# A change to a kernel

A Trainium2 kernel in Tile. Each change is traced through the code before it is run; then its result is given, and at the end why.

## The inputs

From the reference program:

~~~python
D_MODEL = 2048
BATCH = 1
SEQ = 256
DEPTH = 1
N_MIXERS = 4
GROUP_WIDTH = D_MODEL // N_MIXERS
N_HEADS_GLA = 4
N_HEADS_GDN = 4
N_POOL_GROUPS = 4
N_HEADS_FOX = 4
HEAD_DIM = GROUP_WIDTH // 4
GLA_KEY_DIM = HEAD_DIM // 2
GLA_GATE_RANK = 16
GLA_GATE_TAU = 16.0
GDN_CONV = 4
POOL_WINDOWS = (2, 4, 8, 16)
POOL_GROUP_DIM = GROUP_WIDTH // N_POOL_GROUPS
CHUNK = 64
FOX_BLOCK = 128
D_FF = 256 * int(math.ceil(8 * D_MODEL / 3 / 256))
FFN_CONV = 3
EPS = 1e-6
IN_SPLITS = (
    N_HEADS_GLA * GLA_KEY_DIM,
    N_HEADS_GLA * GLA_KEY_DIM,
    GROUP_WIDTH,
    GROUP_WIDTH,
    GLA_GATE_RANK,
    3 * GROUP_WIDTH,
    GROUP_WIDTH,
    N_HEADS_GDN,
    N_HEADS_GDN,
    GROUP_WIDTH,
    GROUP_WIDTH,
    GROUP_WIDTH,
    GROUP_WIDTH,
    N_HEADS_FOX,
)
IN_WIDTH = sum(IN_SPLITS)
SPLIT_IDX = tuple(sum(IN_SPLITS[:i + 1]) for i in range(len(IN_SPLITS) - 1))
HEAD_DIM_2 = 64
NSA_HEADS = 16
NSA_KV_HEADS = 2
NSA_HPG = NSA_HEADS // NSA_KV_HEADS
NEG = -1e30
def setup_inputs(seed=0):
    out = dict(first_inputs(seed))
    for name, value in second_inputs(seed + 1).items():
        if name != "x":
            out[name + "_2"] = value
    return out
def setup_inputs(seed=0):
    import zlib
    import numpy as np
    out = dict(_drawn_inputs(seed))
    spreads = {}
    factors = {'gla_w_lr': 3.4,
     'gla_b_lr': 8.0,
     'gla_norm': 4.491,
     'gdn_a_log': 6.163,
     'gdn_norm': 5.134,
     'pool_scale': 3.726,
     'fox_f_bias': 116.848,
     'ffn_conv_b': 8.0,
     'attn_norm_2': 7.218,
     'cmp_pos_k_2': 8.0,
     'sinks_2': 38.136,
     'ffn_norm_2': 41.7,
     'final_norm_2': 22.082,
     'cmp_pos_v_2': 8.0}
    for name, (base, spread) in spreads.items():
        noise = np.random.default_rng([zlib.crc32(name.encode()), seed]).standard_normal(out[name].shape)
        drawn = base * np.exp(spread * noise) if base else spread * noise
        out[name] = jnp.asarray(drawn.astype(out[name].dtype))
    for name, factor in factors.items():
        out[name] = (out[name] * factor).astype(out[name].dtype)
    return out
~~~

## The kernel

This version passes the check below. Parts that the changes do not touch are left out, as marked.

~~~python
import math
from contextlib import ExitStack
import numpy as np
import concourse.bass as bass
import concourse.tile as tile
from concourse import mybir
F32 = mybir.dt.float32
F32R = mybir.dt.float32r
I32 = mybir.dt.int32
U32 = mybir.dt.uint32
AF = mybir.ActivationFunctionType
ALU = mybir.AluOpType
AX = mybir.AxisListType
PSUM = bass.MemoryType.PSUM
DRAM = bass.MemoryType.DRAM
P = 128
T = 256
D = 2048
KT = D // P
DFF = 5632
FFT = DFF // P
FFG = DFF // 512
EPS = 1e-6
NEG = -1e30
NE = 16384
VEC = {}
# ... lines 27 to 33 left out
NVEC = _o
CST = {}
# ... lines 36 to 40 left out
NCST = _o
CSF = {}
# ... lines 43 to 47 left out
NCSF = _o
def lay(w, kq=4):
    k, n = w.shape
    return np.ascontiguousarray(
        w.reshape(k // (P * kq), kq, P, n // 512, 512).transpose(3, 0, 2, 1, 4)
    ).reshape(n // 512, k // (P * kq), P, kq * 512)
def lay_small(w):
    return np.ascontiguousarray(w.reshape(4, 4, P, 128).transpose(0, 2, 1, 3)).reshape(4, P, 512)
def cols(v):
    return np.ascontiguousarray(v).reshape(-1, P).T
def rep(v):
    return np.broadcast_to(np.ascontiguousarray(v).reshape(1, -1), (P, v.size))
def constants():
# ... lines 61 to 63 left out
    parts = {
        "ident": (s == t).astype(f), "ones": np.ones((P, P), f), "triu": (s <= t).astype(f),
        "iota": np.broadcast_to(a[None, :].astype(f), (P, P)),
        "cv0": (s >= 16 * np.arange(7)[None] + 31).astype(f),
        "cv1": (s + 128 >= 16 * np.arange(15)[None] + 31).astype(f),
    }
    cst = np.concatenate([parts[n] for n, _ in _cst_names], axis=1)
    sol = []
    for lv in range(7):
# ... lines 73 to 75 left out
    pinv = [np.broadcast_to((f(1.0) / np.minimum(pos, w).astype(f))[None], (P, 16)) for w in (2, 4, 8, 16)]
    parts = {
        "negM": np.where(s <= t, f(0), f(NEG)), "negS": np.where(t < s, f(0), f(NEG)),
        "negF": np.where(t <= s, f(0), f(NEG)), "sol": np.concatenate(sol, axis=1),
        "pinv": np.concatenate(pinv, axis=1),
    }
    csf = np.concatenate([parts[n] for n, _ in _csf_names], axis=1)
    gm = []
    for lv in range(7):
# ... lines 85 to 97 left out
    oh[32, 1, (dist < 0) | (dist >= 128)] = NEG
    return cst.astype(f), csf.astype(f), csi, oh.reshape(33, 768)
def prep(i):
    f = np.float32
    out = {}
    out["x"] = np.ascontiguousarray(i["x"][0].T.reshape(KT, P, T).transpose(1, 0, 2)).reshape(P, KT * T)
    wm = i["w_mod"][0]
    out["wmod"] = np.ascontiguousarray(wm.T).reshape(96, P, D)
# ... lines 106 to 108 left out
    seg = {n: w[:, o[j]:o[j + 1]] for j, n in enumerate(
        ["gq", "gk", "gv", "gg", "lr", "qkv", "dg", "db", "da", "pu", "fq", "fk", "fv", "ff"])}
    out["win"] = lay(np.concatenate(
        [seg["qkv"], seg["gq"], seg["gk"], seg["gv"], seg["fq"], seg["fk"], seg["fv"], seg["pu"], seg["dg"], seg["gg"]],
        axis=1))
# ... lines 114 to 120 left out
    out["poolw"] = np.ascontiguousarray(i["pool_w"][0].transpose(1, 0, 2)).reshape(P, 512)
    out["wout"] = lay(i["w_out"][0])
    out["wg"] = lay(i["ffn_w_gate"][0])
    out["wu"] = lay(i["ffn_w_up"][0])
# ... lines 125 to 131 left out
    def pairs(q):
        return q.reshape(D, 2, 8, 64).transpose(0, 2, 1, 3).reshape(D, 1024)
    out["win2"] = lay(np.concatenate([kc, vc, ks, kw, pairs(w2[:, :1024]), pairs(w2[:, 1840:2864])], axis=1))
    out["wkb"] = lay_small(kb)
# ... lines 136 to 158 left out
    out["cst"], out["csf"], out["csi"], out["oh"] = constants()
    return {n: np.ascontiguousarray(a) for n, a in out.items()}
class Model:
    def __init__(self, tc, A, out, dbg=None):
        self.tc, self.nc, self.A, self.out = tc, tc.nc, A, out
        self.dbg = dbg
        self.es = ExitStack()
        self.n = 0
        self.bg = []
        self.rate, self.credit = 1, 0
        self.todo_h, self.after = [], []
        self.forder = False
        self.share, self.cnt = 3, 0
        pool = self.pool
        self.cp = pool("const", 1)
        self.wp = pool("weights", 2)
        self.xp = pool("resid", 1)
        self.dp = pool("scratch", 1, space=DRAM)
        self.pp = self.pool("psum", 8, space=PSUM)
        self.consts()
    def pool(self, name, bufs, es=None, **kw):
        return (es or self.es).enter_context(self.tc.tile_pool(name=name, bufs=bufs, **kw))
    def t(self, pool, shape, dt=F32, tag=None, bufs=None):
        self.n += 1
        kw = {}
        if bufs is not None:
            kw["bufs"] = bufs
        return pool.tile(list(shape), dt, name=f"t{self.n}", tag=tag or f"t{self.n}", **kw)
    def show(self, name, ap):
        if self.dbg is not None:
            self.dbg(self, name, ap)
    def consts(self):
        nc = self.nc
        self.X = self.t(self.xp, [P, KT, T], tag="A")
        xv = self.A["x"].rearrange("p (k t) -> p k t", k=KT)
        self.vec = self.t(self.cp, [P, NVEC])
        nc.scalar.dma_start(self.vec, self.A["vec"])
# ... lines 196 to 212 left out
        nc.vector.tensor_scalar_mul(self.nsink, self.v("sinks"), -1.0)
        self.mod = self.t(self.cp, [P, 96])
        self.am = self.t(self.cp, [P, 32])
    def v(self, name, j=0, n=None):
        o, w = VEC[name]
        return self.vec[:, o + j:o + j + (w if n is None else n)]
    def c(self, name):
        o, w = CST[name]
        return self.cst[:, o:o + w]
    def raw(self, ap, n=2048):
        r = self.t(self.wp, [P, 2048], F32, tag="raw", bufs=3)
        self.nc.sync.dma_start(r[:, :n], ap)
        return r
    def unit(self, ap, n=2048, half=1024):
        nc = self.nc
        self.credit += self.rate
        while self.credit >= 1:
            self.credit -= 1
            if self.bg:
                self.bg.pop(0)()
        r = self.raw(ap, n)
        parts = []
        for o in range(0, n, half):
            w = min(half, n - o)
            h = self.t(self.wp, [P, 1024], F32R, tag="wh", bufs=3)
            l = self.t(self.wp, [P, 1024], F32R, tag="wl", bufs=3)
            nc.scalar.activation(h[:, :w], r[:, o:o + w], AF.Copy)
            self.cnt += 1
            eng = nc.gpsimd if self.share and self.cnt % self.share == 0 else nc.vector
            eng.tensor_sub(l[:, :w], r[:, o:o + w], h[:, :w].bitcast(F32))
            parts.append((h, l))
        return parts
    @staticmethod
    def at(parts, o, w, half=1024):
        h, l = parts[o // half]
        o %= half
        return h[:, o:o + w], l[:, o:o + w]
    def mm3(self, ps, wh, wl, xh, xl, start, stop):
        mm = self.nc.tensor.matmul
        mm(ps, wh, xh, start=start, stop=False, skip_group_check=True)
        mm(ps, wh, xl, start=False, stop=False, skip_group_check=True)
        mm(ps, wl, xh, start=False, stop=stop, skip_group_check=True)
    def bank(self, main=False):
        return self.t(self.pp, [P, 512], F32, tag="main" if main else "bank", bufs=3 if main else 5)
    def banks(self):
        return [self.bank(True), self.bank(True)]
    def all_banks(self):
        return [self.bank(j < 3) for j in range(8)]
    def fm_part(self, bk, hl, XH, XL, kts, first, last, major=False):
        todo = [(j, kt, f) for j, kt in enumerate(kts) for f in range(4)]
        if major or last and not first and self.forder:
            todo.sort(key=lambda x: x[2])
        for j, kt, f in todo:
            self.mm3(bk[f // 2][:, (f % 2) * T:(f % 2) * T + T], *self.at(hl, j * 512 + f * P, P),
                     XH[:, kt], XL[:, kt], first and j == 0 and f % 2 == 0, last and j == len(kts) - 1)
    def small_part(self, ps, hl, XH, XL, kts, first, last):
        for j, kt in enumerate(kts):
            self.mm3(ps, *self.at(hl, j * P, P), XH[:, kt], XL[:, kt], first and j == 0, last and j == len(kts) - 1)
    def tm_part(self, bk, hl, XH, XL, kts, first, last, major=False, n=512):
        todo = [(j, kt, tt) for j, kt in enumerate(kts) for tt in range(2)]
        if major:
            todo.sort(key=lambda x: x[2])
        for j, kt, tt in todo:
            h, l = self.at(hl, j * n, n, 2 * n)
            ts_ = slice(tt * P, tt * P + P)
            self.mm3(bk[tt][:, :n], XH[:, kt, ts_], XL[:, kt, ts_], h, l,
                     first and j == 0, last and j == len(kts) - 1)
    def fm_group(self, wap, XH, XL, nq=4):
        bk = self.banks()
        for q in range(nq):
            self.next_h()
            self.fm_part(bk, self.unit(wap[q]), XH, XL, range(4 * q, 4 * q + 4), q == 0, q == nq - 1)
        return bk
    def tm_group(self, wap, XH, XL, n=512):
        bk = self.banks()
        for q in range(4):
            self.tm_part(bk, self.unit(wap[q], 4 * n, 2 * n), XH, XL, range(4 * q, 4 * q + 4), q == 0, q == 3, n=n)
        return bk
    def rsqrt(self, out, ps, scale):
        nc = self.nc
        nc.scalar.activation(out, ps, AF.Ln, bias=self.eps, scale=scale)
        nc.scalar.activation(out, out, AF.Exp, scale=-0.5)
    def warm(self, src):
        w = self.t(self.hp, [P, 1], tag="warm", bufs=2)
        self.nc.scalar.activation(w, src, AF.Abs)
        self.nc.scalar.activation(w, w, AF.Ln, bias=1.0)
    def split(self, h, l, src):
        self.nc.scalar.activation(h, src, AF.Copy)
        self.nc.vector.tensor_sub(l, src, h.bitcast(F32))
    def colsum(self, acc, n, *more):
        ps = self.bank()
        for i, a in enumerate((acc,) + more):
            self.nc.tensor.matmul(ps[:, :n], self.ones, a, start=i == 0, stop=i == len(more))
        return ps[:, :n]
    def log1p(self, pool, e, shape, tag):
        nc = self.nc
        s = self.t(pool, shape, tag=tag + "s")
        z = self.t(pool, shape, tag=tag + "z")
        q = self.t(pool, shape, tag=tag + "q")
        nc.vector.tensor_scalar_add(q, e, 2.0)
        nc.vector.reciprocal(q, q)
# ... lines 314 to 316 left out
        for k in (13, 11, 9, 7, 5, 3):
            nc.vector.scalar_tensor_tensor(q, q, 1.0 / k, z, ALU.add, ALU.mult)
        nc.vector.scalar_tensor_tensor(q, q, 1.0, s, ALU.add, ALU.mult)
        nc.vector.tensor_scalar_mul(q, q, 2.0)
        return q
    def gemv(self, f):
        nc = self.nc
        two = self.t(self.gp, [P, 1], tag="gtwo")
        for q in range(2):
            s = slice(1024 * q, 1024 * q + 1024)
            r = self.t(self.gp, [P, 1024], F32, tag="graw")
            if self.after:
                nc.vector.tensor_copy(r[:, 0:1], self.after.pop())
            self.gq.dma_start(r, self.A["wmod"][f, :, s])
            init, dst = (self.v("bmod", f, 1), two) if q == 0 else (two, self.mod[:, f:f + 1])
            nc.vector.tensor_tensor_reduce(r, r, self.cb[:, s], 1.0, init, ALU.mult, ALU.add, dst)
    def make_h(self, k, rstd, mul, add=None):
        nc = self.nc
        h = self.t(self.hp, [P, T], tag="hraw", bufs=2)
        nc.vector.scalar_tensor_tensor(h, self.X[:, k], mul, rstd, ALU.mult, ALU.mult)
        if add is None:
            nc.scalar.activation(self.XH[:, k], h, AF.Copy)
            nc.vector.tensor_sub(self.XL[:, k], h, self.XH[:, k].bitcast(F32))
        else:
            nc.scalar.activation(self.XH[:, k], h, AF.Identity, bias=add)
            nc.vector.scalar_tensor_tensor(self.XL[:, k], h, add, self.XH[:, k].bitcast(F32), ALU.add, ALU.subtract)
    def plan_h(self, rstd, mul, add=None):
        self.forder = False
        self.todo_h = [lambda q=q: [self.make_h(k, rstd, mul(k), add(k) if add else None) for k in range(4 * q, 4 * q + 4)]
                       for q in range(4)]
    def next_h(self):
        if self.todo_h:
            self.todo_h.pop(0)()
    def new_h(self):
        self.XH = self.t(self.hp, [P, KT, T], F32R, tag="XH")
        self.XL = self.t(self.hp, [P, KT, T], F32R, tag="XL")
    def sumsq(self, acc, k, scale=1.0, keep=None):
        nc = self.nc
        if keep is not None:
            s = self.t(keep, [P, T], tag="sqk", bufs=8)
            nc.scalar.activation(s, self.X[:, k], AF.Square, scale=scale)
            return s
        if k == 0:
            nc.scalar.activation(acc, self.X[:, k], AF.Square, scale=scale)
        else:
            s = self.t(self.hp, [P, T], tag="hraw", bufs=2)
            nc.scalar.activation(s, self.X[:, k], AF.Square, scale=scale)
            nc.vector.tensor_add(acc, acc, s)
    def front(self):
        nc, A = self.nc, self.A
        es = ExitStack()
        self.hp = self.pool("hidden", 1)
        esM = ExitStack()
        ps = self.bank()[:, :T]
        for k in range(KT):
            sq = self.t(self.hp, [P, T], tag="hraw", bufs=2)
            nc.scalar.activation(sq, self.X[:, k], AF.Square)
            nc.tensor.matmul(ps, self.ones, sq, start=k == 0, stop=k == KT - 1)
        rstd = self.t(self.hp, [P, 2, T], tag="rstd")[:, 0]
        self.rsqrt(rstd, ps, 1.0 / D)
        self.new_h()
        part = self.pool("part", 1, es)
        GQ, GK = self.t(part, [P, 2, T]), self.t(part, [P, 2, T])
        GV, FV = self.t(part, [P, 2, 512]), self.t(part, [P, 2, 512])
        FQ, FK = self.X[:, 0:4], self.X[:, 4:8]
        esA1 = ExitStack()
        self.gp = self.pool("gemv0", 10, esA1)
        self.gq = nc.gpsimd
        bk = self.all_banks()
        b3, bk = bk[:2], bk[2:]
        XH, XL = self.XH, self.XL
        def half(g, lo, b, major=True):
            for q in (lo, lo + 1):
                f = self.tm_part if g in (4, 7) else self.fm_part
                f(b, self.unit(A["win"][g, q]), XH, XL, range(4 * q, 4 * q + 4), q == lo, q == lo + 1, major)
        dest = {3: (GQ, GK), 4: (GV[:, 0], GV[:, 1]), 5: (FQ[:, 0:2], FQ[:, 2:4]), 6: (FK[:, 0:2], FK[:, 2:4]),
                7: (FV[:, 0], FV[:, 1])}
        def keep(g, b):
            for i in range(2):
                nc.scalar.activation(dest[g][i], b[i], AF.Copy, scale=0.125 if (g, i) == (3, 0) else 1.0)
        def rest(g):
            b = self.banks()
            half(g, 2, b, False)
            for i in range(2):
                d = dest[g][i]
                ps = b[i] if len(d.shape) == 2 else b[i].rearrange("p (a t) -> p a t", a=2)
                if (g, i) == (3, 0):
                    nc.vector.scalar_tensor_tensor(d, ps, 0.125, d, ALU.mult, ALU.add)
                else:
                    nc.vector.tensor_add(d, ps, d)
        for j in range(4):
            kts = range(4 * j, 4 * j + 4)
            for k in kts:
                self.gemv(16 + k)
                self.gemv(k)
                nc.vector.scalar_tensor_tensor(self.am[:, k:k + 1], self.mod[:, 16 + k:17 + k], 1.0,
                                               self.v("nmix", k, 1), ALU.add, ALU.mult)
                self.make_h(k, rstd, self.am[:, k:k + 1], self.mod[:, k:k + 1])
            if j < 2:
                self.fm_part(b3, self.unit(A["win"][3, j]), XH, XL, kts, j == 0, j == 1, True)
            if j == 1:
                keep(3, b3)
            for g in range(3):
                self.fm_part(bk[2 * g:2 * g + 2], self.unit(A["win"][g, j]), XH, XL, kts, j == 0, j == 3)
            for g in (4, 5, 6, 7) if j == 1 else ():
                b = self.banks()
                half(g, 0, b)
                keep(g, b)
        self.Y = self.X
        esA1.close()
        self.gq = nc.sync
        self.gp = self.pool("gemv", 2, es)
        self.mp = self.pool("mix", 1, esM)
        self.csf = self.t(self.mp, [P, NCSF])
        nc.scalar.dma_start(self.csf, A["csf"])
        self.csi = self.t(self.mp, [P, 1024], I32)
        nc.scalar.dma_start(self.csi, A["csi"])
        wlr = self.t(self.mp, [16, 256])
        nc.scalar.dma_start(wlr, A["wlr"])
        poolw = self.t(self.mp, [P, 4, P])
        nc.scalar.dma_start(poolw, A["poolw"].rearrange("p (g d) -> p g d", g=4))
        sm = self.bank()[:, :T]
        for j in range(4):
            self.small_part(sm, self.unit(A["wsm"][j], 512), self.XH, self.XL, range(4 * j, 4 * j + 4), j == 0, j == 3)
        SM = self.t(self.mp, [P, T])
        nc.scalar.activation(SM, sm, AF.Copy)
        QK = self.t(self.mp, [P, 8, T], tag="gqk")
        V = self.t(self.mp, [P, 4, T], tag="gv4")
        for i in range(12):
            ps = bk[i // 2][:, (i % 2) * T:(i % 2) * T + T]
            w = [self.v("gconv", 12 * j + i, 1) for j in range(4)]
            y = QK[:, i] if i < 8 else V[:, i - 8]
            nc.scalar.activation(y, ps, AF.Copy, scale=w[3])
            for s in range(1, 4):
                nc.vector.scalar_tensor_tensor(y[:, s:], ps[:, :T - s], w[3 - s], y[:, s:], ALU.mult, ALU.add)
            nc.scalar.activation(y, y, AF.Silu)
        self.bg = [lambda f=f: self.gemv(f) for i in (2, 4, 3) for f in range(16 * i, 16 * i + 16)]
        self.rate = 2
        self.small(SM)
        self.gdn(QK, V)
        for g in (5, 6, 7):
            rest(g)
        self.fox(FQ, FK, FV)
        for g in (3, 4):
            rest(g)
        self.gla(SM, wlr, GQ, GK, GV)
        g = self.fm_group(A["win"][8], XH, XL)
        PU = self.t(self.mp, [P, 4, T], tag="gbv")
        for b in range(2):
            nc.scalar.activation(PU[:, 2 * b:2 * b + 2], g[b], AF.Copy)
        self.poolmix(PU, poolw)
        for gi, O in ((9, self.OD), (10, self.OG)):
            g = self.fm_group(A["win"][gi], XH, XL)
            for b in range(2):
                sg = self.t(self.mp, [P, 2, T], tag="g_U", bufs=2)
                nc.scalar.activation(sg, g[b], AF.Silu)
                nc.vector.tensor_mul(O[:, 2 * b:2 * b + 2], sg, O[:, 2 * b:2 * b + 2])
        self.show("Y", self.Y)
        esM.close()
        xb = self.pool("xold", 1, es)
        X = self.t(xb, [P, KT, T])
        nc.sync.dma_start(X, A["x"].rearrange("p (k t) -> p k t", k=KT))
        self.new_h()
        for q in (2, 3, 1, 0):
            s, y = slice(4 * q, 4 * q + 4), (8, 12, 4, 0)[q]
            self.split(self.XH[:, s], self.XL[:, s], self.Y[:, y:y + 4])
        self.X = self.t(self.xp, [P, KT, T], tag="A")
        kept = []
        acc = self.t(self.hp, [P, T], tag="acc")
        for qs in ((2, 3), (1, 0)):
            for fg in range(4):
                bk = self.banks()
                self.forder = fg == 3 and qs[0] != 2
                for n, q in enumerate(qs):
                    self.fm_part(bk, self.unit(A["wout"][fg, q]), self.XH, self.XL, range(4 * q, 4 * q + 4), n == 0, n == 1)
                for f in range(4):
                    k = 4 * fg + f
                    dst, src = (X, X) if qs[0] == 2 else (self.X, X)
                    nc.vector.scalar_tensor_tensor(dst[:, k], bk[f // 2][:, (f % 2) * T:(f % 2) * T + T],
                                                   self.mod[:, 32 + k:33 + k], src[:, k], ALU.mult, ALU.add)
                    if qs[0] != 2:
                        kept.append(self.sumsq(acc, k, keep=xb if fg == 3 else None))
                if qs[0] != 2 and fg == 1:
                    self.warm(self.X[:, 7, 0:1])
        while self.bg:
            self.bg.pop(0)()
        nc.vector.scalar_tensor_tensor(self.am[:, 16:32], self.mod[:, 64:80], 1.0, self.v("nffn"), ALU.add, ALU.mult)
        ps = self.colsum(acc, T, *kept[12:])
        rstd = self.t(self.hp, [P, 2, T], tag="rstd")[:, 0]
        self.rsqrt(rstd, ps, 1.0 / D)
        self.new_h()
        self.plan_h(rstd, lambda k: self.am[:, 16 + k:17 + k], lambda k: self.mod[:, 48 + k:49 + k])
        self.show("X2", self.X)
        es.close()
    def small(self, SM):
        nc, mp = self.nc, self.mp
        ps = self.bank()
        for tt in range(2):
            nc.tensor.transpose(ps[:, tt * P:tt * P + P], SM[:, tt * P:tt * P + P], self.ident)
        S = self.t(mp, [P, 4, P], tag="g_L", bufs=2)[:, 0:2]
        nc.scalar.activation(S, ps[:, :256], AF.Copy)
        self.beta = self.t(mp, [P, 2, 4])
        nc.scalar.activation(self.beta, S[:, :, 32:36], AF.Exp, scale=-1.0)
        nc.vector.tensor_scalar_add(self.beta, self.beta, 1.0)
        nc.vector.reciprocal(self.beta, self.beta)
        z = self.t(mp, [P, 2, 2, 4])
        for k, n in ((0, "dtb"), (1, "fbias")):
            nc.vector.tensor_tensor(z[:, :, k], S[:, :, 64 + 32 * k:68 + 32 * k],
                                    self.v(n)[:, None, :].to_broadcast([P, 2, 4]), ALU.add)
        e = self.t(mp, [P, 2, 2, 4])
        nc.scalar.activation(e, z, AF.Abs)
        nc.scalar.activation(e, e, AF.Exp, scale=-1.0)
        l = self.log1p(mp, e, [P, 2, 2, 4], "sl")
        na = self.t(mp, [P, 4])
        nc.scalar.activation(na, self.v("alog"), AF.Exp)
        nc.vector.tensor_scalar_mul(na, na, -1.0)
        self.g = self.t(mp, [P, 2, 4])
        nc.vector.scalar_tensor_tensor(self.g, z[:, :, 0], 0.0, l[:, :, 0], ALU.max, ALU.add)
        nc.vector.tensor_tensor(self.g, self.g, na[:, None, :].to_broadcast([P, 2, 4]), ALU.mult)
        self.f = self.t(mp, [P, 2, 4])
        nc.vector.scalar_tensor_tensor(self.f, z[:, :, 1], 0.0, l[:, :, 1], ALU.min, ALU.subtract)
    def rows(self, col, n):
        ps = self.bank()
        for h in range(n):
            self.nc.tensor.transpose(ps[:, h * P:h * P + P], col[:, h:h + 1].to_broadcast([P, P]), self.ident)
        return ps
    def headnorm(self, ps, dst, wcol, tt):
        nc, mp = self.nc, self.mp
        sq = self.t(mp, [P, 512], tag="g_P", bufs=2)
        nc.scalar.activation(sq, ps, AF.Square)
        s = self.colsum(sq, 512)
        r = self.t(mp, [P, 512], tag="g_T", bufs=2)
        self.rsqrt(r, s, 1.0 / P)
        v = lambda a: a.rearrange("p (h t) -> p h t", h=4)
        nc.vector.scalar_tensor_tensor(dst[:, :, tt * P:tt * P + P], v(ps), wcol, v(r), ALU.mult, ALU.mult)
    def gdn(self, Y, V):
        nc, mp = self.nc, self.mp
# ... lines 554 to 559 left out
        for i in range(4):
# ... lines 561 to 566 left out
            nc.vector.scalar_tensor_tensor(Y[:, 2 * i:2 * i + 2], Y[:, 2 * i:2 * i + 2], P ** -0.5 if i < 2 else 1.0, rv,
                                           ALU.mult, ALU.mult)
        Q, K = Y[:, 0:4], Y[:, 4:8]
        ps = new()
# ... lines 571 to 575 left out
        nb = self.t(mp, [P, 4])
        nc.vector.scalar_tensor_tensor(nb, eg, -1.0, self.beta[:, 1], ALU.mult, ALU.mult)
        BV = self.t(mp, [P, 2, 4, P], tag="gbv")
        for c in range(2):
            cs = slice(c * P, c * P + P)
            ps = new()
            for h in range(4):
# ... lines 583 to 585 left out
        AT = self.t(mp, [P, 2, 4, P], tag="gv4")
        QE = self.t(mp, [P, 4, P], tag="g_qe")
        kd = self.t(mp, [P, 4])
        gl = self.t(mp, [P, 4])
        U = []
        for c in range(2):
            cs = slice(c * P, c * P + P)
            gr = self.rows(gc[:, c], 4)
            grv = v4(gr)
# ... lines 595 to 614 left out
            L = self.t(mp, [P, 4, P], tag="g_L", bufs=2)
# ... lines 616 to 621 left out
        ps = new()
# ... lines 623 to 625 left out
        ps = new()
        for h in range(4):
            ti.transpose(ps[:, h * P:h * P + P], K[:, h, 0:P], self.ident)
        KD = self.t(mp, [P, 4, P], tag="g_dt")
        for h in range(4):
            nc.scalar.activation(KD[:, h], ps[:, h * P:h * P + P], AF.Copy, scale=kd[:, h:h + 1])
        ps = new()
        for h in range(4):
            ti.matmul(ps[:, h * P:h * P + P], KD[:, h], u0[:, h], start=True, stop=True)
        S = self.t(mp, [P, 4, P], tag="g_ds")
        nc.scalar.activation(S, ps, AF.Copy)
        ps = new()
# ... lines 638 to 642 left out
        ps = new()
# ... lines 644 to 648 left out
        ps = new()
# ... lines 650 to 652 left out
        ps = new()
# ... lines 654 to 657 left out
    def inverse(self, L):
# ... lines 659 to 663 left out
        U = self.t(mp, [P, 4, P], tag="g_U", bufs=2)
        Ti = self.t(mp, [P, 4, P], tag="g_T", bufs=2)
        M = self.t(mp, [P, 4, P], tag="g_M", bufs=2)
        nc.vector.tensor_mul(M, L, sol(0))
        ps = new()
# ... lines 669 to 672 left out
        for lv in range(1, 7):
            M = self.t(mp, [P, 4, P], tag="g_M", bufs=2)
# ... lines 675 to 690 left out
    def gla(self, SM, wlr, Q, K, V):
# ... lines 692 to 694 left out
        ps = new()
        for tt in range(2):
# ... lines 697 to 706 left out
        ps = new()
# ... lines 708 to 714 left out
        ATT = self.t(mp, [P, 2, 4, P], tag="l_att")
        nc.vector.memset(ATT, 0.0)
        CR = self.t(mp, [P, 2, 2, P], tag="g_er")
        def scores(ke, qe, st):
            ps = [new(), new()]
            for n, (p, s0, t0) in enumerate(st):
                for a in range(2):
                    r = slice(64 * a, 64 * a + 64)
                    ti.matmul(ps[a][:, n * P:n * P + P], ke[r, p * T + s0 * P:p * T + s0 * P + P],
                              qe[r, p * T + t0 * P:p * T + t0 * P + P], start=True, stop=True)
            return ps
        for lv in range(9):
            if lv == 7:
                ke, qe = Kf, Qf
            else:
                B = 2 << lv
                E = self.t(mp, [P, 512], tag="g_M", bufs=2)
# ... lines 732 to 756 left out
        for tt in range(2):
            ps = new()
            for h in range(4):
                o, hs = ps[:, h * P:h * P + P], slice(h * P, h * P + P)
                ti.matmul(o, V[:, tt, hs], ATT[:, h % 2, 2 * (h // 2) + tt], start=True, stop=tt == 0)
                if tt:
                    ti.matmul(o, V[:, 0, hs], CR[:, h % 2, h // 2], start=False, stop=True)
            self.headnorm(ps, self.OG, self.v("glan"), tt)
        self.show("OG", self.OG)
    def fox(self, Q, K, V):
        nc, mp, ti = self.nc, self.mp, self.nc.tensor
        new = lambda: self.bank()
        ps = new()
        ti.matmul(ps[:, 0:4], self.c("triu"), self.f[:, 0], start=True, stop=True)
        ti.matmul(ps[:, 4:8], self.c("triu"), self.f[:, 1], start=True, stop=False)
        ti.matmul(ps[:, 4:8], self.ones, self.f[:, 0], start=False, stop=True)
        F = self.t(mp, [P, 8])
        nF = self.t(mp, [P, 8])
        nc.vector.tensor_copy(F, ps[:, 0:8])
        nc.vector.tensor_scalar_mul(nF, ps[:, 0:8], -1.0)
        FR = self.t(mp, [P, 4, 2, P], tag="l_att")
# ... lines 778 to 781 left out
        for h in range(4):
            PT = self.t(mp, [P, 4, P], tag="g_L", bufs=2)
            pst = new()
            for tt in range(2):
# ... lines 786 to 788 left out
                B = self.t(mp, [P, 512], tag="g_T", bufs=2)
                Ft = F[:, 4 * tt + h:4 * tt + h + 1]
                if tt:
                    nc.vector.tensor_scalar_add(B[:, :P], FR[:, h, 0], Ft)
                nc.vector.scalar_tensor_tensor(B[:, tt * P:n], FR[:, h, tt], Ft, negF, ALU.add, ALU.add)
                nc.vector.scalar_tensor_tensor(B[:, :n], ps[:, :n], P ** -0.5, B[:, :n], ALU.mult, ALU.add)
                m = self.t(mp, [P, 1], tag="f_m", bufs=4)
                nc.vector.tensor_reduce(m, B[:, :n], AX.X, ALU.max, negate=True)
# ... lines 797 to 804 left out
            ps = new()
            hs = slice(h * P, h * P + P)
            ti.matmul(ps[:, 0:P], V[:, 0, hs], PT[:, 0], start=True, stop=True)
            ti.matmul(ps[:, P:T], V[:, 0, hs], PT[:, 1], start=True, stop=False)
            ti.matmul(ps[:, P:T], V[:, 1, hs], PT[:, 2], start=False, stop=True)
            nc.scalar.activation(self.Y[:, h], ps[:, :T], AF.Copy)
    def poolmix(self, Uu, poolw):
        nc, mp, ti = self.nc, self.mp, self.nc.tensor
        for g in range(4):
# ... lines 814 to 821 left out
            d = self.t(mp, [P, 512], tag="g_M", bufs=2)[:, :T]
            nc.vector.tensor_mul(d[:, :16], a[:, :16], self.csf[:, o:o + 16])
            nc.vector.tensor_sub(d[:, :16], d[:, :16], Uu[:, g, :16])
            nc.vector.scalar_tensor_tensor(d[:, 16:], a[:, 16:], 0.5 ** (g + 1), Uu[:, g, 16:], ALU.mult, ALU.subtract)
            ps = self.bank()
            ti.matmul(ps[:, :T], poolw[:, g], d, start=True, stop=True)
            nc.scalar.activation(self.Y[:, 4 + g], ps[:, :T], AF.Copy, scale=self.v("pscale", g, 1))
    def ffn(self):
        nc, A = self.nc, self.A
        es = ExitStack()
        fp = self.pool("ffn", 2, es)
        self.gp = self.pool("gemv", 3, es)
        self.share = 0
        blocks = [(0, 3), (3, 6), (6, 9), (9, 11)]
        acc = self.t(self.hp, [P, T], tag="acc")
        acc2 = self.t(fp, [P, T], tag="acc2", bufs=1)
        pend = None
        kept = []
        def down(b, AH, AL, last):
            g0, g1 = blocks[b]
            for fg in range(4):
                bk = self.banks()
                self.forder = fg == 3 and last
                for q in range(g0, g1):
                    self.fm_part(bk, self.unit(A["wd"][fg, q]), AH, AL, range(4 * (q - g0), 4 * (q - g0) + 4),
                                 q == g0, q == g1 - 1)
                for f in range(4):
                    k = 4 * fg + f
                    nc.vector.scalar_tensor_tensor(self.X[:, k], bk[f // 2][:, (f % 2) * T:(f % 2) * T + T],
                                                   self.mod[:, 80 + k:81 + k], self.X[:, k], ALU.mult, ALU.add)
                    if last:
                        kp = fp if fg == 3 else None
                        kept.append((self.sumsq(acc, k, keep=kp), self.sumsq(acc2, k, scale=self.v("nfin", k, 1), keep=kp)))
                if last and fg == 1:
                    self.warm(self.X[:, 7, 0:1])
        for b, (g0, g1) in enumerate(blocks):
            AH = self.t(fp, [P, 12, T], F32R, tag="AH")
            AL = self.t(fp, [P, 12, T], F32R, tag="AL")
            for g in range(g0, g1):
                pg = self.fm_group(A["wg"][g], self.XH, self.XL)
                gs = self.t(fp, [P, 4, T], tag="gs")
                for f in range(4):
# ... lines 864 to 867 left out
                    for s in (1, 2):
                        nc.vector.scalar_tensor_tensor(gs[:, f, s:], ps[:, :T - s], w[2 - s], gs[:, f, s:], ALU.mult, ALU.add)
                    nc.scalar.activation(gs[:, f], gs[:, f], AF.Silu)
                pu = self.fm_group(A["wu"][g], self.XH, self.XL)
                for h in range(2):
                    a = gs[:, 2 * h:2 * h + 2]
                    nc.vector.tensor_mul(a, a, pu[h].rearrange("p (a t) -> p a t", a=2))
                    o = 4 * (g - g0) + 2 * h
                    self.split(AH[:, o:o + 2], AL[:, o:o + 2], a)
                if g == 0:
                    self.after = [AL[:, 0, 0:1].bitcast(F32)] * 3
                    self.bg = [lambda f=f: self.gemv(f) for f in range(80, 96)]
                    self.rate = 0.35
            if b == 1:
                self.relative(fp, AL[0:1, 11, 0:1].bitcast(F32))
            if pend:
                down(*pend, False)
            pend = (b, AH, AL)
        down(*pend, True)
        kept = kept[12:]
        ps = self.colsum(acc, T, *(a for a, _ in kept))
        ps2 = self.bank()[:, :T]
        for i, a in enumerate([acc2] + [b for _, b in kept]):
            nc.tensor.matmul(ps2, self.ones, a, start=i == 0, stop=False)
        for i, a in enumerate([acc] + [a for a, _ in kept]):
            nc.tensor.matmul(ps2, self.epsm, a, start=False, stop=i == 4)
        r = self.t(self.hp, [P, 2, T], tag="rstd")
        nc.scalar.activation(r[:, 0], ps2, AF.Ln, bias=self.eps2, scale=1.0 / D)
        nc.scalar.activation(r[:, 1], ps, AF.Ln, bias=self.eps, scale=1.0 / D)
        nc.scalar.activation(r, r, AF.Exp, scale=-0.5)
        self.new_h()
        self.plan_h(r[:, 0], lambda k: self.wan[:, k:k + 1])
        self.r3 = r[:, 1]
        es.close()
    def relative(self, pool, after):
        nc = self.nc
        rel = self.t(pool, [33, 32], bufs=1)
        nc.vector.tensor_copy(rel[0:1, 0:1], after)
        nc.gpsimd.dma_start(rel, self.A["rel"])
        oh = self.t(pool, [33, 2, 384], bufs=1)
        nc.gpsimd.dma_start(oh, self.A["oh"].rearrange("b (a x) -> b a x", a=2))
        relD = self.t(self.dp, [32, 384])
        self.relR = self.t(self.dp, [32, P, 384])
        for a in range(2):
            ps = self.bank()
            nc.tensor.matmul(ps[0:16, :384], rel[:, 16 * a:16 * a + 16], oh[:, a], start=True, stop=True)
            row = self.t(pool, [16, 384], tag="relrow", bufs=1)
            nc.scalar.activation(row, ps[0:16, :384], AF.Copy)
            h = slice(16 * a, 16 * a + 16)
            nc.gpsimd.dma_start(relD[h], row)
            nc.gpsimd.dma_start(self.relR[h], relD[h][:, None, :].to_broadcast([16, P, 384]))
    def bias_pair(self, a, i):
        b = self.t(self.ap, [P, 2, T], tag="bias", bufs=3)
        rv = self.relR[:, :, :]
        src = bass.AP(tensor=rv.tensor, offset=rv.offset + (16 * a + i) * P * 384 + 127,
                      ap=[[383, P], [8 * P * 384, 2], [1, T]])
        self.nc.gpsimd.dma_start(b, src)
        return b
    def attention(self):
        nc, A, ti = self.nc, self.A, self.nc.tensor
        es = ExitStack()
        ap = self.pool("att", 1, es)
        self.ap = ap
        new = self.bank
        XH, XL = self.XH, self.XL
        w2c = self.t(ap, [P, 192])
        nc.gpsimd.dma_start(w2c, A["w2c"])
        bk = self.banks()
        kbp = self.bank(True)
# ... lines 937 to 943 left out
        KCV = self.t(ap, [P, 2, T])
        nc.scalar.activation(KCV, bk[0], AF.Copy)
        KS = self.t(ap, [P, 3, T])
# ... lines 947 to 949 left out
        def q_group(gi):
            qb = self.fm_group(A["win2"][1 + gi], XH, XL)
            Q = self.t(ap, [P, 4, T], tag="q", bufs=2)
            for b in range(2):
                nc.scalar.activation(Q[:, 2 * b:2 * b + 2], qb[b], AF.Copy, scale=0.125)
            return Q
        g = self.tm_group(A["wtm"], XH, XL, 432)
        VV = self.t(ap, [P, 2, 384])
        GT = self.t(ap, [P, 2, 48])
        for tt in range(2):
# ... lines 960 to 963 left out
        SW = self.t(ap, [P, 2, T])
        nc.gpsimd.dma_start(SW[0:64], KCV[64:128])
        nc.gpsimd.dma_start(SW[64:128], KCV[0:64])
        KCC = self.t(ap, [P, 16])
        VCC = self.t(ap, [16, 2, 64])
        Q0 = q_group(0)
        for a in range(2):
            KP = self.t(ap, [P, 16, 30], tag="kp", bufs=2)
# ... lines 972 to 996 left out
        def heads(gi, Q):
            for j in range(4):
                i = 4 * (gi % 2) + j
                bias = self.bias_pair(gi // 2, i)
                O = self.t(ap, [P, 2, P], tag="otm", bufs=2)
# ... lines 1002 to 1010 left out
        kept = []
        def project(qs, last):
            for q in qs:
                s = slice(4 * q, 4 * q + 4)
# ... lines 1015 to 1038 left out
        ps = self.colsum(acc, T, *kept[12:])
        rstd = self.t(self.hp, [P, 2, T], tag="rstd")[:, 0]
# ... lines 1041 to 1045 left out
    def logits(self, out, m, ps, bias, init=3e38):
        self.nc.vector.tensor_tensor_reduce(out, ps, bias, -1.0, init, ALU.add, ALU.min, m)
    def nsa_pair(self, q, KS, KCC, VV, VCC, gates, bias, O):
        nc, ap, ti, new = self.nc, self.ap, self.nc.tensor, self.bank
        rows = [slice(0, 64), slice(64, 128)]
        ps = [[new(), new()] for _ in range(2)]
        for tt in range(2):
# ... lines 1053 to 1063 left out
        B = []
# ... lines 1065 to 1118 left out
    def swa_pair(self, q, KS, VV, bias, O, i):
        nc, ap, ti, new = self.nc, self.ap, self.nc.tensor, self.bank
        rows = [slice(0, 64), slice(64, 128)]
        ps = [new(), new()]
# ... lines 1123 to 1129 left out
        B = []
# ... lines 1131 to 1158 left out
    def peer(self):
        nc, A, ti = self.nc, self.A, self.nc.tensor
# ... lines 1161 to 1165 left out
        XH, XL = self.XH, self.XL
        sub = self.t(sp, [P, 2, P])
        nc.gpsimd.dma_start(sub, A["subk"].rearrange("p (a n) -> p a n", a=2))
        GE = self.t(self.dp, [32, P, 4 * T])
        GD = self.t(self.dp, [8, P, P, 32])
        E1 = self.t(sp, [P, 2, 8, 16])
        E2 = self.t(sp, [P, 2, 8, 16])
        GG = self.t(sp, [P, 2, 8, 16])
        def scores(g):
            qb = self.fm_group(A["wq"][g], XH, XL)
            Q = self.t(sp, [P, 4, T], tag="q", bufs=1)
            for b in range(2):
                nc.scalar.activation(Q[:, 2 * b:2 * b + 2], qb[b], AF.Copy)
            for tt in range(2):
# ... lines 1180 to 1182 left out
                S = self.t(sp, [P, 4, P], tag="s", bufs=4)
# ... lines 1184 to 1186 left out
        ET = self.t(sp, [P, 3, T])
        GH = self.t(sp, [P, 2, T], F32R)
        def turn():
            for j, src in enumerate((E1, E2, GG)):
                ps = new()
                for tt in range(2):
                    ti.transpose(ps[:, tt * P:tt * P + P], src[:, tt].rearrange("p h k -> p (h k)"), self.ident)
                nc.scalar.activation(ET[:, j], ps[:, :T], AF.Copy)
            self.split(GH[:, 0], GH[:, 1], ET[:, 2])
        iota = self.c("iota")
        GB = [None]
        XT = self.t(ep, [P, 2, D])
        def residual(tt, c):
            ps = new()
            for j in range(4):
                ti.transpose(ps[:, j * P:j * P + P], self.X[:, 4 * c + j, tt * P:tt * P + P], self.ident)
            nc.scalar.activation(XT[:, tt, 512 * c:512 * c + 512], ps, AF.Copy)
# ... lines 1204 to 1222 left out
        self.rate = 0.34
# ... lines 1224 to 1243 left out
        bk = self.all_banks()
        def rows(hl, WH, WL, e, first, last, tts=(0, 1), cs=range(4)):
            for tt in tts:
                t = slice(tt * P, tt * P + P)
                for c in cs:
                    self.mm3(bk[4 * tt + c], WH[:, e, t], WL[:, e, t], *self.at(hl, c * 512, 512), first, last)
        for g in range(32):
# ... lines 1251 to 1254 left out
            WH = self.t(vp, [P, 4, T], F32R, tag="gwh")
            WL = self.t(vp, [P, 4, T], F32R, tag="gwl")
# ... lines 1257 to 1279 left out
        for tt in range(2):
# ... lines 1281 to 1303 left out
    def select(self, S, E1, E2, GG, g, tt, a):
        nc, sp = self.nc, self.sp
        V = self.t(sp, [P, 2, 16], tag="sv", bufs=2)
        I = self.t(sp, [P, 2, 16], U32, tag="si", bufs=2)
        If = self.t(sp, [P, 2, 16], tag="sif", bufs=2)
# ... lines 1309 to 1312 left out
        C = self.t(sp, [P, 16, 16], tag="sc", bufs=2)
# ... lines 1314 to 1320 left out
        G = GG[:, tt, h]
# ... lines 1322 to 1328 left out
        M = self.t(sp, [P, 2, 16, 16], tag="sm", bufs=1)
# ... lines 1330 to 1336 left out
    def top16(self, s, v, i):
        nc = self.nc
        nc.vector.max(v[:, 0:8], s)
        nc.vector.max_index(i[:, 0:8], v[:, 0:8], s)
        nc.vector.match_replace(s, v[:, 0:8], s, -3e38)
        nc.vector.max(v[:, 8:16], s)
        nc.vector.max_index(i[:, 8:16], v[:, 8:16], s)
    def close(self):
        self.es.close()
def model_kernel(tc, A, out):
    m = Model(tc, A, out)
    m.front()
    m.ffn()
    m.attention()
    m.peer()
    m.close()
def kernel(**inputs):
# ... lines 1354 to 1356 left out
    arrays, A = {}, {}
    for name, a in prep({n: np.asarray(v) for n, v in inputs.items()}).items():
        arrays[f"in_{name}"] = a
        A[name] = nc.dram_tensor(f"in_{name}", a.shape, mybir.dt.from_np(a.dtype), kind="ExternalInput").ap()
    out = nc.dram_tensor("out_0", (T, D), F32, kind="ExternalOutput").ap()
# ... lines 1362 to 1366 left out
~~~

## The check

Each version is built for the chip and then run in the instruction-level simulator with its race detector on. The run must end, and the outputs must be finite and agree with the reference within bounds. A version can fail by a data race, a semaphore race, a deadlock, NaN or inf, wrong values, a read of memory that it has not written, or a refusal by the build. The simulator fills memory that was never written with NaN and refuses most reads of bytes that still belong to an earlier tile. Tile gives a tile its slot at its first write; tiles of one tag take their slots in the order in which the code first writes them, while other ready work may be reordered; a deadlock over slots is found when the kernel is built.

## Change 1, to the kernel above

~~~diff
--- before.py
+++ after.py
@@ -168,7 +168,6 @@
         self.rate, self.credit = 1, 0
         self.todo_h, self.after = [], []
         self.forder = False
-        self.share, self.cnt = 3, 0
         pool = self.pool
         self.cp = pool("const", 1)
         self.wp = pool("weights", 2)
@@ -223,7 +222,7 @@
         r = self.t(self.wp, [P, 2048], F32, tag="raw", bufs=3)
         self.nc.sync.dma_start(r[:, :n], ap)
         return r
-    def unit(self, ap, n=2048, half=1024):
+    def unit(self, ap, n=2048, half=1024, whole=False):
         nc = self.nc
         self.credit += self.rate
         while self.credit >= 1:
@@ -231,27 +230,36 @@
             if self.bg:
                 self.bg.pop(0)()
         r = self.raw(ap, n)
+        if whole:
+            return r
         parts = []
         for o in range(0, n, half):
             w = min(half, n - o)
             h = self.t(self.wp, [P, 1024], F32R, tag="wh", bufs=3)
             l = self.t(self.wp, [P, 1024], F32R, tag="wl", bufs=3)
             nc.scalar.activation(h[:, :w], r[:, o:o + w], AF.Copy)
-            self.cnt += 1
-            eng = nc.gpsimd if self.share and self.cnt % self.share == 0 else nc.vector
-            eng.tensor_sub(l[:, :w], r[:, o:o + w], h[:, :w].bitcast(F32))
+            nc.vector.tensor_sub(l[:, :w], r[:, o:o + w], h[:, :w].bitcast(F32))
             parts.append((h, l))
         return parts
     @staticmethod
     def at(parts, o, w, half=1024):
+        if not isinstance(parts, list):
+            return parts[:, o:o + w], None
         h, l = parts[o // half]
         o %= half
         return h[:, o:o + w], l[:, o:o + w]
     def mm3(self, ps, wh, wl, xh, xl, start, stop):
         mm = self.nc.tensor.matmul
+        if wl is None or xl is None:
+            mm(ps, wh, xh, start=start, stop=stop, skip_group_check=True)
+            return
         mm(ps, wh, xh, start=start, stop=False, skip_group_check=True)
         mm(ps, wh, xl, start=False, stop=False, skip_group_check=True)
         mm(ps, wl, xh, start=False, stop=stop, skip_group_check=True)
+    def act(self, hl, XH, XL, kt, ts=slice(None)):
+        if isinstance(hl, list):
+            return XH[:, kt, ts], XL[:, kt, ts]
+        return self.XF[kt][:, ts], None
     def bank(self, main=False):
         return self.t(self.pp, [P, 512], F32, tag="main" if main else "bank", bufs=3 if main else 5)
     def banks(self):
@@ -264,10 +272,10 @@
             todo.sort(key=lambda x: x[2])
         for j, kt, f in todo:
             self.mm3(bk[f // 2][:, (f % 2) * T:(f % 2) * T + T], *self.at(hl, j * 512 + f * P, P),
-                     XH[:, kt], XL[:, kt], first and j == 0 and f % 2 == 0, last and j == len(kts) - 1)
+                     *self.act(hl, XH, XL, kt), first and j == 0 and f % 2 == 0, last and j == len(kts) - 1)
     def small_part(self, ps, hl, XH, XL, kts, first, last):
         for j, kt in enumerate(kts):
-            self.mm3(ps, *self.at(hl, j * P, P), XH[:, kt], XL[:, kt], first and j == 0, last and j == len(kts) - 1)
+            self.mm3(ps, *self.at(hl, j * P, P), *self.act(hl, XH, XL, kt), first and j == 0, last and j == len(kts) - 1)
     def tm_part(self, bk, hl, XH, XL, kts, first, last, major=False, n=512):
         todo = [(j, kt, tt) for j, kt in enumerate(kts) for tt in range(2)]
         if major:
@@ -275,7 +283,7 @@
         for j, kt, tt in todo:
             h, l = self.at(hl, j * n, n, 2 * n)
             ts_ = slice(tt * P, tt * P + P)
-            self.mm3(bk[tt][:, :n], XH[:, kt, ts_], XL[:, kt, ts_], h, l,
+            self.mm3(bk[tt][:, :n], *self.act(hl, XH, XL, kt, ts_), h, l,
                      first and j == 0, last and j == len(kts) - 1)
     def fm_group(self, wap, XH, XL, nq=4):
         bk = self.banks()
@@ -340,6 +348,13 @@
         else:
             nc.scalar.activation(self.XH[:, k], h, AF.Identity, bias=add)
             nc.vector.scalar_tensor_tensor(self.XL[:, k], h, add, self.XH[:, k].bitcast(F32), ALU.add, ALU.subtract)
+    def make_whole(self, k, rstd, mul, add):
+        nc = self.nc
+        x = self.XF[k]
+        nc.vector.scalar_tensor_tensor(x, self.X[:, k], mul, rstd, ALU.mult, ALU.mult)
+        nc.vector.tensor_scalar_add(x, x, add)
+        nc.scalar.activation(self.XH[:, k], x, AF.Copy)
+        nc.vector.tensor_sub(self.XL[:, k], x, self.XH[:, k].bitcast(F32))
     def plan_h(self, rstd, mul, add=None):
         self.forder = False
         self.todo_h = [lambda q=q: [self.make_h(k, rstd, mul(k), add(k) if add else None) for k in range(4 * q, 4 * q + 4)]
@@ -376,6 +391,9 @@
         self.rsqrt(rstd, ps, 1.0 / D)
         self.new_h()
         part = self.pool("part", 1, es)
+        esF = ExitStack()
+        XF = self.t(self.pool("whole", 1, esF), [P, KT, T])
+        self.XF = [XF[:, k] for k in range(KT)]
         GQ, GK = self.t(part, [P, 2, T]), self.t(part, [P, 2, T])
         GV, FV = self.t(part, [P, 2, 512]), self.t(part, [P, 2, 512])
         FQ, FK = self.X[:, 0:4], self.X[:, 4:8]
@@ -388,7 +406,7 @@
         def half(g, lo, b, major=True):
             for q in (lo, lo + 1):
                 f = self.tm_part if g in (4, 7) else self.fm_part
-                f(b, self.unit(A["win"][g, q]), XH, XL, range(4 * q, 4 * q + 4), q == lo, q == lo + 1, major)
+                f(b, self.unit(A["win"][g, q], whole=lo == 0), XH, XL, range(4 * q, 4 * q + 4), q == lo, q == lo + 1, major)
         dest = {3: (GQ, GK), 4: (GV[:, 0], GV[:, 1]), 5: (FQ[:, 0:2], FQ[:, 2:4]), 6: (FK[:, 0:2], FK[:, 2:4]),
                 7: (FV[:, 0], FV[:, 1])}
         def keep(g, b):
@@ -411,19 +429,20 @@
                 self.gemv(k)
                 nc.vector.scalar_tensor_tensor(self.am[:, k:k + 1], self.mod[:, 16 + k:17 + k], 1.0,
                                                self.v("nmix", k, 1), ALU.add, ALU.mult)
-                self.make_h(k, rstd, self.am[:, k:k + 1], self.mod[:, k:k + 1])
+                self.make_whole(k, rstd, self.am[:, k:k + 1], self.mod[:, k:k + 1])
             if j < 2:
-                self.fm_part(b3, self.unit(A["win"][3, j]), XH, XL, kts, j == 0, j == 1, True)
+                self.fm_part(b3, self.unit(A["win"][3, j], whole=True), XH, XL, kts, j == 0, j == 1, True)
             if j == 1:
                 keep(3, b3)
             for g in range(3):
-                self.fm_part(bk[2 * g:2 * g + 2], self.unit(A["win"][g, j]), XH, XL, kts, j == 0, j == 3)
+                self.fm_part(bk[2 * g:2 * g + 2], self.unit(A["win"][g, j], whole=True), XH, XL, kts, j == 0, j == 3)
             for g in (4, 5, 6, 7) if j == 1 else ():
                 b = self.banks()
                 half(g, 0, b)
                 keep(g, b)
         self.Y = self.X
         esA1.close()
+        esF.close()
         self.gq = nc.sync
         self.gp = self.pool("gemv", 2, es)
         self.mp = self.pool("mix", 1, esM)
@@ -451,7 +470,7 @@
                 nc.vector.scalar_tensor_tensor(y[:, s:], ps[:, :T - s], w[3 - s], y[:, s:], ALU.mult, ALU.add)
             nc.scalar.activation(y, y, AF.Silu)
         self.bg = [lambda f=f: self.gemv(f) for i in (2, 4, 3) for f in range(16 * i, 16 * i + 16)]
-        self.rate = 2
+        self.rate = 1.25
         self.small(SM)
         self.gdn(QK, V)
         for g in (5, 6, 7):
@@ -476,10 +495,11 @@
         xb = self.pool("xold", 1, es)
         X = self.t(xb, [P, KT, T])
         nc.sync.dma_start(X, A["x"].rearrange("p (k t) -> p k t", k=KT))
-        self.new_h()
+        XF = self.t(xb, [P, KT, T])
+        self.XF = [XF[:, k] for k in range(KT)]
         for q in (2, 3, 1, 0):
-            s, y = slice(4 * q, 4 * q + 4), (8, 12, 4, 0)[q]
-            self.split(self.XH[:, s], self.XL[:, s], self.Y[:, y:y + 4])
+            y = (8, 12, 4, 0)[q]
+            nc.scalar.activation(XF[:, 4 * q:4 * q + 4], self.Y[:, y:y + 4], AF.Copy)
         self.X = self.t(self.xp, [P, KT, T], tag="A")
         kept = []
         acc = self.t(self.hp, [P, T], tag="acc")
@@ -488,7 +508,7 @@
                 bk = self.banks()
                 self.forder = fg == 3 and qs[0] != 2
                 for n, q in enumerate(qs):
-                    self.fm_part(bk, self.unit(A["wout"][fg, q]), self.XH, self.XL, range(4 * q, 4 * q + 4), n == 0, n == 1)
+                    self.fm_part(bk, self.unit(A["wout"][fg, q], whole=True), None, None, range(4 * q, 4 * q + 4), n == 0, n == 1)
                 for f in range(4):
                     k = 4 * fg + f
                     dst, src = (X, X) if qs[0] == 2 else (self.X, X)
@@ -831,7 +851,6 @@
         es = ExitStack()
         fp = self.pool("ffn", 2, es)
         self.gp = self.pool("gemv", 3, es)
-        self.share = 0
         blocks = [(0, 3), (3, 6), (6, 9), (9, 11)]
         acc = self.t(self.hp, [P, T], tag="acc")
         acc2 = self.t(fp, [P, T], tag="acc2", bufs=1)
~~~

### Trace

**Step 1. The hunks in order.**
1. `__init__`: `self.share, self.cnt` removed.
2. `unit`: new `whole` argument returns the `raw` tile (F32, tag "raw", 3 slots); the low-part subtract is always on VectorE.
3. `at`, `mm3`, new `act`: a non-list gives one matmul on F32 operands.
4. `fm_part`, `small_part`, `tm_part`: activations come through `act`.
5. New `make_whole`: writes `XF[k]`, `XH[:, k]`, `XL[:, k]`.
6. `front`: pool "whole" holding `XF` [P, 16, 256]; `half` uses whole tiles when `lo == 0`; the j loop uses whole tiles; `esF.close()`.
7. `rate` 2 becomes 1.25.
8. Output projection: `XF` in pool "xold" replaces `new_h` and `split`; `wout` units are whole.
9. `ffn`: `self.share = 0` removed.

**Step 2. Names share and cnt.** Could a printed line still read them? The only readers were the two lines in `unit`, both removed. Assignments in unprinted parts of `peer` or `attention` would be harmless; an unprinted read cannot be excluded but is not assumed.

**Step 3. Types through unit, at, act and mm3.** With `whole=True`, `hl` is a tile, so `isinstance(parts, list)` is false and `at` gives `r[:, o:o+w], None`.
- `fm_part`, j=0, f=0: columns 0:128. j=3, f=3: 1536+384=1920 to 2048, the tile's end. `act` gives `XF[kt][:, slice(None)]`, [128, 256]. `mm3` gets `wl` None and issues one matmul, F32 by F32.
- `tm_part`: `at(hl, j*512, 512, 1024)` ignores `half` and gives [128, 512]. `act` gives `XF[kt][:, 0:128]` or `128:256` as stationary; `xl` is None. The output is [128, 512] fp32, exactly one 2 KiB bank, matching the Trainium skill's limit of 512 moving columns.
- With a list, `act` returns the `XH[:, kt, ts]` and `XL` views; `slice(None)` keeps all columns.

F32R and F32 are never mixed in one matmul: `raw` and both `XF` tiles are F32. F32 matmuls already occur in `colsum`.

**Step 4. Accumulation bits.** The first bank holds f=0 and f=1 side by side, the second f=2 and f=3. Start is `first and j == 0 and f % 2 == 0`.
- Plain order, first part: j=0 f=0 starts and clears bank 0's bits; f=1 has no start and finds clear bits, so it overwrites; f=2 starts bank 1; f=3 overwrites. Middle trip j=2: all accumulate. For the win groups 0–2, j=3 in the outer loop ends with stop.
- Major order: f=0 for all j, then f=1 without start; its columns are still clear, since f=0 set only columns 0:256. f=2 then clears the other bank.

Formerly the first of three matmuls carried start and the last stop; now one carries both. A start arriving after a neighbour's partial sum would be the fault, but f=0 precedes f=1 in both orders. On the TensorE queue matmuls complete in program order, as the Trainium skill's PSUM page states.

**Step 5. make_whole.** Does every reader find written bytes? For k=0, `scalar_tensor_tensor(x, self.X[:, k], mul, rstd, ...)` writes all 256 columns; `tensor_scalar_add(x, x, add)` adds the `mod[:, k:k+1]` column just produced by `gemv(k)`. Then XH is copied from x and XL = x − XH, both tracked. The value equals the former h + add. The in-place add covers exactly the same range, so no element is shifted. A column as scalar is used already in `fox` with `Ft`.

Trips: j=0 writes k 0–3, and the matmuls read kts 0–3. j=1 writes 4–7; `half(g, 0, b)` then reads q=0 and 1, that is kt 0–7. j=3 writes 12–15. `keep(5)` and `keep(6)` overwrite `X[:, 0:8]` at j=1, after `make_whole` has read k 0–7; the tracked write-after-read orders it. XH and XL are complete for `rest`, which calls `half(g, 2, b, False)` and hence the split path.

**Step 6. Pool life and order.** "part" opens on `es`, "whole" on `esF`, "gemv0" on `esA1`. They close `esA1`, then `esF`: last in, first out. Can stale `XF` be read after `esF.close()`? Units until `wout` are `wsm`, `rest` and `fm_group`, all without `whole`; `act` goes to XH and XL. The new list is set before `wout`. Tiles of "mix" that take the old bytes wait on the release, which depends on the matmuls reading `XF`; those precede the `sm` matmuls and do not need any mix tile. No cycle arises.

**Step 7. Slots of raw.** A raw slot is now held until its matmuls read it. Load n waits until the matmuls of an earlier part have freed one of the three slots; those matmuls need only `XF` and PSUM banks that are already granted or that an earlier `keep` empties. At j=1, group 4's `banks()` need main slots; main 0 and 1 were `b3`, emptied by `keep(3, b3)` before. Bank demand is unchanged, and these matmuls need nothing that waits for a later load, so the wait is finite.

**Step 8. Space.** In the first phase: weights 24+12+12=48 KiB, resid 16, hidden about 37 (XH 16, XL 16, hraw 2, rstd 2, acc 1), part 12, whole 16, gemv0 about 40. That is about 169 KiB. The constants are partly left out; the visible parts (`cb` 8 KiB, `cst` of about 534 columns, `vec`, small ones) suggest roughly 15. The sum is near 185 of about 208. At the projection: 48+16+37+12+8, plus xold 16+16+8, plus constants, about 177 KiB, since `esM` is closed. There is margin in both.

**Step 9. Rate 1.25.** Could `mod[:, 32+k]` be read before its gemv is traced? The list starts with f 32–47. Units before `wout`: rest(5,6,7) 6, rest(3,4) 4, groups 8, 9, 10 give 12, so 22 × 1.25 = 27.5, hence 27 gemvs. All 16 needed are traced. `wout` has 16 units: total 47.5, so 47 done; `while self.bg` issues the last one before `mod[:, 64:80]` is read. The leftover credit stays below 1 and can only bring the ffn gemvs slightly forward. There, 40 units before the first `down` give 14, and by `fg == 3` all 16 have been issued.

**Step 10. Output projection.** `XF[:, 4q:4q+4]` from y = 4, 0, 12, 8 for q = 2, 3, 1, 0 is the old mapping, and all 16 blocks are written. `fm_part(..., None, None, ...)`: would `None[:, kt]` be evaluated? `act` indexes XH only for a list; these units are whole. The new `self.X` in tag "A" is first written in the (1, 0) pass, after the ACT copies have read Y. The closing `new_h` still supplies XH and XL to ffn.

**Step 11. Removed GpSimd subtracts.** VectorE now performs them; its operands r, h and l are the same SBUF tiles, with all accesses tracked. GpSimd keeps only DMA issue in this phase.

**Step 12. Weighing.** No fault was found. The riskiest new access is the F32 matmul on `self.XF[kt]` after its first pool closes; it is closed by `if isinstance(hl, list)` together with the reassigned list before `wout`. Numerically, one fp32 product should be no worse than the three-term split. Remaining risk is the unprinted constant sizes and unseen readers of `share`. The forecast is that the version will pass.

Verdict before the run: it passes the check (chance of passing: 88 in 100).

### Result

The version passed the check. It also gave the right result on a Trainium2 chip.

## Why change 1 passed

A near version deadlocked:

~~~text
DeadlockException: Deadlock detected!
Tile t660_3368 (needed by I-3667, InstTensorScalarPtr from kernel.py::511) is waiting for a slot of tag 'A' of pool 'resid' (bufs=1); all of that tag's slots are held by t1_69.
Tile t725_3682 (needed by I-3694, InstMatmult from kernel.py::254) is waiting for a slot of tag 'main' of pool 'psum' (bufs=3); all of that tag's slots are held by t708_3608, t709_3609, t724_3681.
Tile t751_3793 (needed by I-3794, InstDMACopy from kernel.py::223) is waiting for a slot of tag 'raw' of pool 'weights' (bufs=3); all of that tag's slots are held by t729_3690, t733_3715, t744_3761.
[cut]
~~~

From that version to this one:

~~~diff
--- before.py
+++ after.py
@@ -496,5 +496,9 @@
         X = self.t(xb, [P, KT, T])
         nc.sync.dma_start(X, A["x"].rearrange("p (k t) -> p k t", k=KT))
-        self.XF = [self.Y[:, y + k] for y in (8, 12, 4, 0) for k in range(4)]
+        XF = self.t(xb, [P, KT, T])
+        self.XF = [XF[:, k] for k in range(KT)]
+        for q in (2, 3, 1, 0):
+            y = (8, 12, 4, 0)[q]
+            nc.scalar.activation(XF[:, 4 * q:4 * q + 4], self.Y[:, y:y + 4], AF.Copy)
         self.X = self.t(self.xp, [P, KT, T], tag="A")
         kept = []
~~~

The easiest place to break is the slot of tag "A" in pool "resid" (bufs=1). `self.Y = self.X` keeps the first X tile in it, and the second projection pass writes a new `self.X` of the same tag. That write can have the slot only after the last read of Y.

The near version made `self.XF` a list of views of `self.Y`, so the `wout` matmuls of both passes read Y. The first evacuation of pass `(1, 0)` writes the new `self.X`, while the matmuls of fg 1 to 3 in that pass must still read Y. The message shows the cycle: t660_3368, for an InstTensorScalarPtr, waits for "A", held by t1_69. An InstMatmult waits for "main", whose three slots are held; likely the two filled banks of fg 0 are waiting for that evacuation. A load then waits for "raw".

Here `nc.scalar.activation(XF[:, 4 * q:4 * q + 4], self.Y[:, y:y + 4], AF.Copy)` runs four times and reads all 16 blocks of Y. The matmuls read the tile in "xold", so Y can be released before any later matmul. The rule, that a tile gets its slot at its first write, comes from the stated check and the message.

The trace in hindsight. Step 10 decided it: the new `self.X` "is first written in the (1, 0) pass, after the ACT copies have read Y". It did not spell out the cycle over "A" and "main" that the copies prevent, and step 12 ranked another access as the riskiest.

Recounted: 22 units before `wout` at 1.25 give 27 gemvs, and 38 give 47, leaving one of 48, as step 9 says.

Step 2 rested on left-out lines for `share`, step 8 on partly unseen constants, step 11 on left-out mixers, and step 12 on a guess about fp32 accuracy. The pass settles the build, the space and the accuracy within the check. The chip gave the right result in its own run.

To carry over. When a split or copy is dropped so that matmuls read an old tile in place, check whether that tile's single-slot tag is written anew while later matmuls still read it, and whether those matmuls need banks that only the new write empties.
